# A change to a kernel

A Trainium2 kernel in raw Bass. Each change is traced through the code before it is run; then its result is given, and at the end why.

## The inputs

From the reference program:

~~~python
D_MODEL = 1024
BATCH = 1
SEQ = 512
DEPTH = 2
GRID_W = 64
CTX_LEN = 256
EPS = 1e-6
F32 = jnp.float32
N_EVEN = (DEPTH + 1) // 2
N_ODD = DEPTH // 2
SSD_HEADS = 16
SSD_HEAD_DIM = 64
SSD_INNER = SSD_HEADS * SSD_HEAD_DIM
SSD_GROUPS = 2
SSD_R = SSD_HEADS // SSD_GROUPS
SSD_STATE = 128
SSD_BC = SSD_GROUPS * SSD_STATE
SSD_CHUNK = 128
DT_MIN = 1e-3
DT_MAX = 1e-1
MLSTM_HEADS = 4
MLSTM_QK_DIM = 128
MLSTM_V_DIM = 256
MLSTM_QK = MLSTM_HEADS * MLSTM_QK_DIM
MLSTM_INNER = MLSTM_HEADS * MLSTM_V_DIM
MLSTM_CHUNK = 128
CONV_K = 3
CONV_CH = SSD_INNER + 2 * SSD_BC + 2 * MLSTM_QK
CONV_SPLITS = (SSD_INNER, SSD_BC, SSD_BC, MLSTM_QK, MLSTM_QK)
EVEN_SPLITS = (CONV_CH, SSD_INNER, MLSTM_INNER, MLSTM_INNER, 2 * SSD_HEADS, 2 * MLSTM_HEADS, 2 * MLSTM_HEADS)
EVEN_PROJ = sum(EVEN_SPLITS)
EVEN_MIX = SSD_INNER + MLSTM_INNER
ATT_HEAD_DIM = 64
SWA_HEADS = 8
SWA_KV_HEADS = 2
DENSE_HEADS = 8
DENSE_KV_HEADS = 2
WINDOW = 128
BLOCK = 128
ROPE_THETA = 10000.0
N_GROUPS = 4
~~~

The reference program's inputs, by name, type and shape:

~~~text
x: float32 [1, 512, 1024]
c: float32 [1, 1024]
ctx: float32 [1, 256, 1024]
c_ctx: float32 [1024]
ada_w: float32 [2, 1024, 6144]
ada_b: float32 [2, 6144]
norm1_w: float32 [2, 1024]
norm2_w: float32 [2, 1024]
ev_w_in: float32 [1, 1024, 5680]
ev_conv_w: float32 [1, 3, 2560]
ev_conv_b: float32 [1, 2560]
ev_dt_bias: float32 [1, 2, 16]
ev_a_log: float32 [1, 2, 16]
ev_d_skip: float32 [1, 16]
ev_ssd_norm_w: float32 [1, 1024]
ev_ig_bias: float32 [1, 2, 4]
ev_fg_bias: float32 [1, 2, 4]
ev_mlstm_norm_w: float32 [1, 1024]
ev_w_out: float32 [1, 2048, 1024]
od_w_in: float32 [1, 1024, 1536]
od_sink: float32 [1, 8]
od_q_norm_w: float32 [1, 64]
od_k_norm_w: float32 [1, 64]
od_w_out: float32 [1, 1024, 1024]
moe_w_group: float32 [2, 1024, 4]
moe_w_expert: float32 [2, 1024, 16]
moe_w_gate: float32 [2, 4, 4, 1024, 256]
moe_w_up: float32 [2, 4, 4, 1024, 256]
moe_w_down: float32 [2, 4, 4, 256, 1024]
final_norm_w: float32 [1024]
~~~

## The kernel

This version passes the check below. Parts that the changes do not touch are left out, as marked.

~~~python
from contextlib import ExitStack
import numpy as np
import concourse.bass as bass
from concourse import mybir
from concourse.alu_op_type import AluOpType as ALU
F32 = mybir.dt.float32
BF16 = mybir.dt.bfloat16
I32 = mybir.dt.int32
ACT = mybir.ActivationFunctionType
AX = mybir.AxisListType
P = 128
D = 1024
KD = D // P
# ... lines 14 to 31 left out
def wait_alone(eng, sem, value, passed):
    eng.wait_ge(sem, value)
    eng.sem_inc(passed, 1)
# ... lines 35 to 73 left out
def phase_front(kit):
    nc, A, consts, aT = kit.nc, kit.A, kit.consts, kit.aT
    with ExitStack() as st:
        sb = lambda n, s, d=F32: st.enter_context(nc.sbuf_tensor(f"fr_{n}", s, d))
        ps = lambda n, s: st.enter_context(nc.psum_tensor(f"fr_{n}", s, F32))
# ... lines 79 to 86 left out
        S = lambda n: kit.sem("fr_" + n)
# ... lines 88 to 92 left out
        ss_ready, rs_half, rs_ready, xn_ready, x_turned, act_out, dve_out = (
            S(n) for n in ("ss_ready", "rs_half", "rs_ready", "xn_ready", "x_turned", "act_out", "dve_out"))
# ... lines 95 to 115 left out
        def _(act):
# ... lines 117 to 139 left out
            for T in range(NT):
                act.wait_ge(x_turned, T + 1)
# ... lines 142 to 149 left out
        def _(dve):
# ... lines 151 to 161 left out
            for T in range(NT):
                dve.wait_ge(x_turned, T + 1)
# ... lines 164 to 175 left out
        def _(pe):
# ... lines 177 to 181 left out
            for T in range(NT):
# ... lines 183 to 188 left out
                last.then_inc(x_turned, 1)
# ... lines 190 to 202 left out
        last = nc.tensor.matmul(out[32 * j:32 * j + 32, :], ccol[:, k, :], w[:, j * BANK:(j + 1) * BANK],
                                start=(k == 0), stop=(k == KD - 1))
# ... lines 205 to 233 left out
    kit.w_tail = scope.enter_context(kit.nc.sbuf_tensor("ie_w_tail", [P, KD, TAILW], F32))
    kit.w_conv = [scope.enter_context(kit.nc.sbuf_tensor(f"ie_w_conv{h}", [P, KD, 2 * P], F32)) for h in range(2)]
    kit.tail_clear, kit.tail_loaded = kit.sem("ie_tail_clear"), kit.sem("ie_tail_loaded")
    kit.w_loaded = [kit.sem(f"ie_w_loaded{h}") for h in range(2)]
# ... lines 238 to 245 left out
    kit.clear_first, kit.load_first = clear_first, load_first
def phase_in_even(kit):
# ... lines 248 to 262 left out
    with ExitStack() as st:
# ... lines 264 to 293 left out
        S = lambda n: kit.sem("ie_" + n)
# ... lines 295 to 307 left out
        kit.z_stored = z_stored = [S(f"z_stored{s}") for s in range(4)]
# ... lines 309 to 325 left out
        def gates(dve, V, ch):
# ... lines 327 to 333 left out
            def chunks(x):
                return x[:, :].rearrange("r (t q) -> r t q", q=P)
# ... lines 336 to 346 left out
            dve.sem_inc(act_needs, 1)
# ... lines 348 to 391 left out
            ch(TT(chunks(r["f"]), sc["tot"][:, :].unsqueeze(2).to_broadcast([NDT, NT, P]), chunks(r["ac"]), ALU.subtract))
            ch(TT(chunks(g["bf"]), gc["min"][:, :].unsqueeze(2).to_broadcast([NML, NT, P]), chunks(g["M"]), ALU.subtract))
            ch(TT(chunks(g["bb"]), chunks(g["g"]), gc["end"][:, :].unsqueeze(2).to_broadcast([NML, NT, P]), ALU.subtract))
            ch(TT(gc["end2"][:, :], gc["min"][:, :], gc["end"][:, :], ALU.subtract))
            dve.sem_inc(act_needs, 1)
# ... lines 397 to 544 left out
        def _(pool):
# ... lines 546 to 568 left out
            for s in range(4):
                pool.sem_inc(stage_free[s], 1)
            kit.retire("fr_")
            for m in range(GROUPS):
# ... lines 573 to 575 left out
                if 2 <= m < GROUPS - 2:
                    pool.wait_ge(z_stored[(m - 2) % 4], (m - 2) // 4 * 16 + 16)
                    pool.sem_inc(stage_free[(m - 2) % 4], 1)
        @block.scalar
        def _(act):
# ... lines 581 to 615 left out
            for s in range(4):
                act.sem_inc(z_taken[s], 1)
            zvo_out(act)
        @block.vector
        def _(dve):
            V = nc.vector
            ch = Chain(dve, chain_v)
            for _n in range(2):
                dve.sem_inc(u_free, 1)
                dve.sem_inc(tok_ready, 1)
# ... lines 626 to 629 left out
            def taps(p):
                h = p % 2
                for t in range(2):
# ... lines 633 to 643 left out
                    dve.sem_inc(u_free, 1)
# ... lines 645 to 690 left out
    after = kit.room5[:, 2 * (NT + 1) * D:RING * SLOT]
    kit.room, kit.beside = after[:, 0:20 * TOK], after[:, 20 * TOK:20 * TOK + 2 * BANK]
# ... lines 693 to 699 left out
    kit.rc_tiles = {n: [part(*shape) for _d in range(2)] for n, shape in (
        ("bcq", (12, P)), ("xb", (SSD_HEADS * SSD_P + SSD_GROUPS * SSD_STATE,)), ("kt", (ML_HEADS, ML_QK)), ("v1", (ML_HEADS, ML_V + 1)),
        ("mt", (SSD_HEADS, P)), ("pt", (ML_HEADS, P)), ("qw", (ML_HEADS, P)))}
    kit.rc_loaded = {n: [kit.sem(f"rc_{n}_loaded{d}") for d in range(2)] for n in kit.rc_tiles}
# ... lines 704 to 713 left out
def phase_recurrent(kit):
# ... lines 715 to 725 left out
    with ExitStack() as st:
        sb = lambda n, s: st.enter_context(nc.sbuf_tensor(f"rc_{n}", s, F32))
        two = lambda n, s: [sb(f"{n}{d}", s) for d in range(2)]
        ps = lambda n, s: st.enter_context(nc.psum_tensor(f"rc_{n}", s, F32))
# ... lines 730 to 740 left out
        S = lambda n: kit.sem("rc_" + n)
# ... lines 742 to 750 left out
        y_last, kit.wr_loaded = S("y_last"), S("wr_loaded")
        first_skip, first_gated, first_squared, first_mean, first_root = (
            S(n) for n in ("first_skip", "first_gated", "first_squared", "first_mean", "first_root"))
        kit.first_loaded = first_loaded = S("first_loaded")
# ... lines 755 to 933 left out
        def _(pe):
            MM = nc.tensor.matmul
            def scores(n):
# ... lines 937 to 941 left out
                for g in range(SSD_GROUPS):
                    MM(ps_s[:, BANK + g * P:BANK + (g + 1) * P], bcq[d][:, g, :], bcq[d][:, 2 + g, :], start=True, stop=True)
                for h in range(ML_HEADS):
                    last = MM(ps_s[:, h * P:(h + 1) * P], bcq[d][:, 8 + h, :], bcq[d][:, 4 + h, :], start=True, stop=True)
                last.then_inc(scores_ready, 1)
            def step(n):
                d = n % 2
                if n >= 2:
# ... lines 950 to 953 left out
                    for g in range(SSD_GROUPS):
                        last = MM(ps_a[:, g * BANK:(g + 1) * BANK], bcq[d][:, 2 + g, :], hst[d][:, g * QUARTER:(g + 1) * QUARTER, :], start=True, stop=True)
# ... lines 956 to 961 left out
                    for h in range(ML_HEADS):
                        MM(ps_n[:, h, 0:NV1], qw[d][:, h, :], cst[d][:, h, :], start=True, stop=False)
# ... lines 964 to 969 left out
                for h in range(ML_HEADS):
                    last = MM(ps_n[:, h, 0:NV1], pt[d][:, h, :], v1[d][:, h, :], start=(n < 2), stop=True)
# ... lines 972 to 977 left out
                for h in range(SSD_HEADS):
                    if h % QUARTER == 0:
                        pe.wait_ge(mt_ready, n * SSD_GROUPS + h // QUARTER + 1)
                    last = MM(ps_a[:, h * SSD_P:(h + 1) * SSD_P], mt[d][:, h, :], xdt[d][:, h, :], start=True, stop=True)
# ... lines 982 to 988 left out
                for g in range(SSD_GROUPS):
                    last = MM(ps_a[:, g * BANK:(g + 1) * BANK], xb[d][:, HD + g * P:HD + (g + 1) * P], xde[d][:, g * QUARTER:(g + 1) * QUARTER, :], start=True, stop=True)
# ... lines 991 to 993 left out
                for h in range(ML_HEADS):
                    last = MM(ps_n[:, h, 0:NV1], kw[d][:, h, :], v1[d][:, h, :], start=True, stop=True)
# ... lines 996 to 1099 left out
def phase_out(kit, layer, sources, w_out, K, h_out):
# ... lines 1101 to 1110 left out
    with ExitStack() as st:
        sb = lambda n, s, d=F32: st.enter_context(nc.sbuf_tensor(f"po{layer}_{n}", s, d))
        ps = lambda n, s: st.enter_context(nc.psum_tensor(f"po{layer}_{n}", s, F32))
        w = kit.room5[:, 2 * (NT + 1) * D:RING * SLOT].rearrange("p (k d) -> p k d", d=D) if even else None
        gate, sc2, sh2 = ([sb(f"{n}{s}", [P, D]) for s in range(len(sources))] for n in ("gate", "sc2", "sh2"))
# ... lines 1116 to 1137 left out
        S = lambda n: kit.sem(f"po{layer}_" + n)
# ... lines 1139 to 1146 left out
        kit.t_stored = t_stored
# ... lines 1148 to 1197 left out
        def _(pool):
# ... lines 1199 to 1201 left out
            for s, (src, tile0, n_src, cond) in enumerate(sources):
                for dst, c, sem in ((gate[s], 2, gate_loaded[s]), (sc2[s], 4, mod_loaded[s]), (sh2[s], 3, mod_loaded[s])):
# ... lines 1204 to 1240 left out
        def _(act):
            ACTV = nc.scalar.activation
            def prepare(n):
# ... lines 1244 to 1255 left out
                act.sem_inc(ss_ready, 1)
# ... lines 1257 to 1297 left out
        def _(dve):
# ... lines 1299 to 1307 left out
            def scale(n, sums):
# ... lines 1309 to 1320 left out
                dve.sem_inc(in_free, 1)
# ... lines 1322 to 1324 left out
            def gates(n, c):
# ... lines 1326 to 1332 left out
                TT(n1[:, cols], ps_y[:, cols], gate[s][:, cols], ALU.mult).then_inc(gated, 1)
# ... lines 1334 to 1351 left out
            def fold_router():
                dve.wait_ge(cols_turned, 1)
                ch(V.tensor_copy(vcol[:, :, :].rearrange("p v k -> p (v k)"), ps_r[:, 32:32 + NV * KD]))
                dve.sem_inc(cols_out, 1)
# ... lines 1356 to 1362 left out
                dve.sem_inc(part_ready, 1)
            def take_shift():
                dve.wait_ge(part_summed, 1)
                ch(V.tensor_copy(shift[:, :, :].rearrange("p s n -> p (s n)"), ps_r[:, BANK - 20 * len(sources):BANK]))
                dve.sem_inc(cols_out, 1)
# ... lines 1368 to 1372 left out
            if even:
                dve.sem_inc(mix_ready, 1)
                dve.sem_inc(in_free, 1)
# ... lines 1376 to 1504 left out
NGRP, EPG, FF = 4, 4, 256
# ... lines 1506 to 1510 left out
class Places:
    def __init__(self, tiles, fixed, strips, order, ring):
# ... lines 1513 to 1517 left out
        self.last = {q: (len(self.items) - 1 - self.items[::-1].index(q)) // LANES for q in order}
# ... lines 1519 to 1521 left out
        self.before = {q: order[i - RING] if i >= RING else None for i, q in enumerate(order)}
        self.whole = ring[len(order) % RING]
        self.times = [len([q for q in order if self.slot[q] == s]) for s in range(RING)]
# ... lines 1525 to 1558 left out
def route_stage(kit, layer, tile0, N, st, ps_one, ps_two):
# ... lines 1560 to 1583 left out
    S = lambda n: kit.sem(f"rt{layer}_" + n)
    exp_asked, exp_given, chosen, counted, spread, placed, given, listed = (
        S(n) for n in ("exp_asked", "exp_given", "chosen", "counted", "spread", "placed", "given", "listed"))
    slots_ready, named, chain_v = S("slots_ready"), S("named"), S("chain_v")
    ids0_ready, hot0_ready, first_listed, first_ready, planned, weighed = (
        S(n) for n in ("ids0_ready", "hot0_ready", "first_listed", "first_ready", "planned", "weighed"))
    kit.planned, kit.weighed = planned, weighed
# ... lines 1591 to 1646 left out
    def vector(dve):
# ... lines 1648 to 1660 left out
        dve.sem_inc(exp_asked, 1)
# ... lines 1662 to 1673 left out
        dve.sem_inc(exp_asked, 1)
# ... lines 1675 to 1686 left out
        STT(kit.slots_in[:, 0:1], first[:, 1:2], float(P), first[:, 0:1], ALU.mult, ALU.add).then_inc(first_ready, 1)
# ... lines 1688 to 1692 left out
        dve.sem_inc(named, 1)
# ... lines 1694 to 1712 left out
            ch(TT(full[a][:, :, :], full[a][:, :, :], slots[:, :, :], ALU.mult))
            ch(RED(posf[:, :, a], full[a][:, :, :], AX.X, ALU.add))
        pos = posf[:, :, :].rearrange("p n a -> p (n a)")
        ch(TT(past[:, :, :], pos.unsqueeze(2).to_broadcast([P, NQ, NE]), tab[:, R_EDGE:R_EDGE + NE].unsqueeze(1).to_broadcast([P, NQ, NE]), ALU.is_ge))
        dve.sem_inc(spread, 1)
        ch(RED(reach[:, :], past[:, :, :], AX.X, ALU.add))
        ch(STT(row[:, :], reach[:, :], -float(P), pos, ALU.mult, ALU.add))
        TT(row_hot[:, :, :], tab[:, R_ROW:R_ROW + P].unsqueeze(1).to_broadcast([P, NQ, P]), row[:, :].unsqueeze(2).to_broadcast([P, NQ, P]), ALU.is_equal).then_inc(placed, 1)
        ch(TT(cmp[:, :, :], tab[:, R_NUM:R_NUM + MAXGEN].unsqueeze(2).to_broadcast([P, MAXGEN, NEXP]),
              end[:, :].unsqueeze(1).to_broadcast([P, MAXGEN, NEXP]), ALU.is_ge))
        ch(RED(cexp[:, :], cmp[:, :, :], AX.X, ALU.add))
        ch(TS(cexp[:, :], cexp[:, :], float(NEXP - 1), None, ALU.min))
        ch(V.tensor_copy(kit.plan[:, NEXP:NEXP + MAXGEN], cexp[:, :]))
        dve.wait_ge(listed, 1)
        ch(V.tensor_copy(sums[:, :, :], ps_list[:, 0:2 * NE].rearrange("p (a c) -> p a c", a=2)))
        ch(TT(split[:, :, :], sums[:, :, 0:NCK], sums[:, :, 1:NE], ALU.subtract))
        ch(STT(split[:, 0, :], split[:, 1, :], float(P), split[:, 0, :], ALU.mult, ALU.add))
        V.tensor_copy(kit.slots_in[:, 1:NCK], split[:, 0, 1:NCK]).then_inc(slots_ready, 1)
        ch(V.tensor_copy(kit.plan[:, NEXP + MAXGEN:NEXP + MAXGEN + 1], end[:, NEXP - 1:NEXP]))
        ch(V.tensor_copy(kit.pos[:, 0:N, :], posf[:, :, :]))
        dve.sem_inc(planned, 1)
    def weigh(dve):
        V = nc.vector
        TT, TS, RED = V.tensor_tensor, V.tensor_scalar, V.tensor_reduce
        ch = kit.route_chain
        dve.wait_ge(exp_given, 2)
        ch(RED(pg[:, :, 0], ex[:, :, :], AX.X, ALU.add))
        ch(TS(m1[:, :, :], e2[:, :, :], 1.0, None, ALU.add))
        ch(TT(pg[:, :, :], pg[:, :, :], m1[:, :, :], ALU.mult))
        ch(V.reciprocal(kit.wts[:, 0:N, 0:1], pg[:, :, :]))
        TT(kit.wts[:, 0:N, 1:2], kit.wts[:, 0:N, 0:1], e2[:, :, :], ALU.mult).then_inc(weighed, 1)
    return {"sync": sync, "gpsimd": gpsimd, "scalar": scalar, "tensor": tensor, "vector": vector, "weigh": weigh}
SLOT = 3 * KD * FF
def begin_weights(kit, layer):
    A = kit.A
    GU = 2 * KD * FF
    kit.wgu = [kit.slot[s][:, 0:GU].rearrange("p (c k f) -> p c k f", c=2, k=KD) for s in range(RING)]
    kit.wd = [kit.slot[s][:, GU:GU + FF // P * D].rearrange("p (k d) -> p k d", d=D) for s in range(RING)]
    kit.wgu_loaded, kit.wd_loaded = ([kit.sem(f"ex{layer}_{n}{j}") for j in range(RING)] for n in ("wgu_loaded", "wd_loaded"))
    kit.w_views = [A[n][layer].rearrange("g e (p k) f -> (g e) p k f", p=P) for n in ("moe_w_gate", "moe_w_up", "moe_w_down")]
    def load_c(sp, e, s, c):
        sp.dma_start(kit.wgu[s][:, c, :, :], kit.w_views[c][bass.ds(e, 1)].rearrange("a p k f -> p (a k) f")).then_inc(kit.wgu_loaded[s], 16)
    def load_gu(sp, e, s):
        for c in range(2):
            load_c(sp, e, s, c)
    def load_d(sp, e, s):
        sp.dma_start(kit.wd[s][:, :, :], kit.w_views[2][bass.ds(e, 1)].rearrange("a p k f -> p (a k) f")).then_inc(kit.wd_loaded[s], 16)
    kit.load_c, kit.load_gu, kit.load_d = load_c, load_gu, load_d
def load_early(kit, sp, layer, piece):
    q, c = piece // 3, piece % 3
    if c < 2:
        kit.load_c(sp, q, PLACES[layer].slot[q], c)
    else:
        kit.load_d(sp, q, PLACES[layer].slot[q])
def begin_experts(kit, layer, scope):
    nc = kit.nc
    kit.xg = [scope.enter_context(nc.sbuf_tensor(f"ex{layer}_xg{j}", [P, D], F32)) for j in range(2)]
    kit.x_loaded = [kit.sem(f"ex{layer}_x_loaded{j}") for j in range(2)]
    def gather_pass(pool, c):
        pool.indirect_dma_start(out=kit.xg[c % 2][:, :], out_offset=None, in_=kit.t,
                                in_offset=bass.IndirectOffsetOnAxis(ap=kit.slots_in[:, c:c + 1], axis=0)).then_inc(kit.x_loaded[c % 2], 16)
    kit.gather_pass = gather_pass
def phase_experts(kit, layer, tile0, N):
    nc, A, consts = kit.nc, kit.A, kit.consts
    places = PLACES[layer]
    NP = places.passes
    WHOLE = places.whole
    WB = NP % 2
    times, slot, nth = places.times, places.slot, places.nth
    held = [len([c for c in range(NP) if c % 2 == s]) for s in range(2)]
    with ExitStack() as st:
        sb = lambda n, s, d=F32: st.enter_context(nc.sbuf_tensor(f"ex{layer}_{n}", s, d))
        ps = lambda n, s: st.enter_context(nc.psum_tensor(f"ex{layer}_{n}", s, F32))
        two = lambda n, s, d=F32: [sb(f"{n}{j}", s, d) for j in range(2)]
        wgu, wd, xg = kit.wgu, kit.wd, kit.xg
        xT, hid, hT, y = two("xT", [P, KD, P]), two("hid", [P, FF]), two("hT", [P, FF // P, P]), two("y", [P, D])
        idx, root = sb("idx", [P, 1], I32), sb("root", [P, 1])
        ps_gu = [ps(f"ps_gu{j}", [P, 2, FF]) for j in range(2)]
        ps_h, ps_x, ps_d = ps("ps_h", [P, 2, FF]), ps("ps_x", [P, KD, P]), ps("ps_d", [P, D])
        S = lambda n: kit.sem(f"ex{layer}_" + n)
# ... lines 1793 to 1799 stand in the diff
        def chunks(eng):
            eng.wait_ge(kit.planned, 1)
            return eng.value_load(kit.plan[0:1, NEXP + MAXGEN:NEXP + MAXGEN + 1], min_val=1, max_val=MAXGEN)
        @block.sync
        def _(sp):
            route["sync"](sp)
            for i, (q, part) in enumerate(places.loads):
                e = sp.value_load(kit.plan[0:1, q:q + 1], min_val=0, max_val=NEXP - 1)
                if part == 0:
                    sp.wait_ge(gu_ready, places.last[places.before[q]] + 1)
                    kit.load_gu(sp, e, slot[q])
                else:
                    sp.wait_ge(d_ready, places.last[places.before[q]] + 1)
                    kit.load_d(sp, e, slot[q])
                if i == 9:
                    if layer == 0:
                        kit.load_odd_small(sp)
                    else:
                        kit.load_final(sp)
            sp.wait_ge(d_ready, places.ends[WHOLE] + 1)
            sp.sem_inc(whole_free, 1)
            with sp.Fori(0, chunks(sp)) as i:
                e = sp.value_load(kit.plan[0:1, bass.ds(i + NEXP, 1)], min_val=0, max_val=NEXP - 1)
# ... lines 1823 to 1828 stand in the diff
                kit.load_odd(sp)
            else:
                kit.final["sync"](sp)
# ... lines 1832 to 1847 stand in the diff
                for t in range(NT - CT):
                    kit.gather_final(pool, t)
        @block.tensor
        def _(pe):
            MM, TR = nc.tensor.matmul, nc.tensor.transpose
            def turn_x(c, s, loaded):
                pe.wait_ge(x_loaded[s], loaded)
                for k in range(KD):
                    last = TR(ps_x[:, k, :], xg[s][:, k * P:(k + 1) * P], consts[:, 0:P])
                last.then_inc(x_turned, 1)
            def turn_pass(c):
                if c:
                    pe.wait_ge(xT_act, c)
                    if c > 1:
                        pe.wait_ge(xT_dve, c - 1)
                turn_x(c, c % 2, c // 2 * 16 + 16)
            def gate_up(c):
                s = c % 2
                pe.wait_ge(xT_act, c + 1)
                if c:
                    pe.wait_ge(xT_dve, c)
                mine = places.items[c * LANES:(c + 1) * LANES]
                for q in sorted(set(mine)):
                    if places.first[q] == c:
                        pe.wait_ge(wgu_loaded[slot[q]], 32 * nth[q])
                for k in range(KD):
                    for j, q in enumerate(mine):
                        rows = slice(j * LANE, (j + 1) * LANE)
                        last = MM(ps_gu[s][rows, :, :], xT[s][:, k, rows], wgu[slot[q]][:, :, k, :], start=(k == 0), stop=(k == KD - 1))
                last.then_inc(gu_ready, 1)
            def turn_h(c, s):
                pe.wait_ge(hid_ready, c + 1)
                for k in range(FF // P):
                    last = TR(ps_h[:, s, k * P:(k + 1) * P], hid[s][:, k * P:(k + 1) * P], consts[:, 0:P])
                last.then_inc(h_turned, 1)
            def down(c):
                s = c % 2
                mine = places.items[c * LANES:(c + 1) * LANES]
                for q in sorted(set(mine)):
                    if places.first[q] == c:
                        pe.wait_ge(wd_loaded[slot[q]], 16 * nth[q])
                pe.wait_ge(hT_ready, c + 1)
                if c:
                    if layer == 0:
                        pe.wait_ge(y_act, c)
                    pe.wait_ge(y_dve, c)
                for h in range(2):
                    for k in range(FF // P):
                        for j, q in enumerate(mine):
                            rows = slice(j * LANE, (j + 1) * LANE)
# ... lines 1898 to 1903 stand in the diff
            turn_pass(1)
# ... lines 1905 to 1924 stand in the diff
                if layer == 0:
                    pe.wait_ge(y_act, i + NP)
                pe.wait_ge(y_dve, i + NP)
                for h in range(2):
                    for k in range(FF // P):
                        last = MM(ps_d[:, h * BANK:(h + 1) * BANK], hT[WB][:, k, :], wd[WHOLE][:, k, h * BANK:(h + 1) * BANK],
                                  start=(k == 0), stop=(k == FF // P - 1))
# ... lines 1932 to 1937 stand in the diff
                act.wait_ge(x_turned, c + 1)
                half = KD if whole else KD // 2
                nc.scalar.copy(xT[s][:, 0:half, :], ps_x[:, 0:half, :]).then_inc(xT_act, 1)
            def gate(c, s):
                act.wait_ge(gu_ready, c + 1)
                nc.scalar.activation(hid[s][:, :].rearrange("p (k q) -> p k q", q=P), ps_gu[s][:, 0, :].rearrange("p (q k) -> p k q", q=P), ACT.Silu).then_inc(silu_ready, 1)
            def give(c, s, stored):
                act.wait_ge(d_ready, c + 1)
                if layer == 0:
                    if stored is not None:
                        act.wait_ge(y_stored[s], stored)
                    nc.scalar.copy(y[s][:, 0:BANK], ps_d[:, 0:BANK]).then_inc(y_act, 1)
                    act.wait_ge(y_act, c + 1)
                act.wait_ge(y_dve, c + 1)
                act.dma_start(kit.y[bass.ds(c * P, P), :], y[s][:, :]).then_inc(y_stored[s], 16)
            route["scalar"](act)
            take_x(0, 0, whole=True)
# ... lines 1955 to 1973 stand in the diff
            if layer:
                kit.final["scalar"](act)
        @block.vector
        def _(dve):
            V = nc.vector
            def take_x(c, s):
                dve.wait_ge(x_turned, c + 1)
                V.tensor_copy(xT[s][:, KD // 2:KD, :], ps_x[:, KD // 2:KD, :]).then_inc(xT_dve, 1)
            def gate(c, s):
                turned = hid[s][:, :].rearrange("p (k q) -> p k q", q=P)
                dve.wait_ge(silu_ready, c + 1)
                V.tensor_tensor(turned, turned, ps_gu[s][:, 1, :].rearrange("p (q k) -> p k q", q=P), ALU.mult).then_inc(hid_ready, 1)
            def take_h(c, s):
                dve.wait_ge(h_turned, c + 1)
                V.tensor_copy(hT[s][:, :, :], ps_h[:, s, :].rearrange("p (k q) -> p k q", q=P)).then_inc(hT_ready, 1)
            def give(c, s, stored):
                dve.wait_ge(d_ready, c + 1)
                if stored is not None:
                    dve.wait_ge(y_stored[s], stored)
                if layer == 0:
                    V.tensor_copy(y[s][:, BANK:D], ps_d[:, BANK:D]).then_inc(y_dve, 1)
                else:
                    V.tensor_tensor(y[s][:, :], ps_d[:, :], kit.fgate[:, :], ALU.mult).then_inc(y_dve, 1)
            route["vector"](dve)
            gate(0, 0)
            take_x(1, 1)
            route["weigh"](dve)
# ... lines 2001 to 2017 stand in the diff
    nc, A = kit.nc, kit.A
    sb = lambda n, s: scope.enter_context(nc.sbuf_tensor(f"fn_{n}", s, F32))
    kit.fx, kit.fgate, kit.fw = sb("x", [P, NT - CT, D]), sb("gate", [P, D]), sb("w", [P, D])
    over = kit.room5[:, 2 * SLOT:4 * SLOT].rearrange("p (a t d) -> p a t d", a=3, d=D)
    kit.fya, kit.fyb, kit.fxn = over[:, 0, :, :], over[:, 1, :, :], over[:, 2, :, :]
    kit.fx_loaded, kit.frow_loaded = kit.sem("fn_x_loaded"), kit.sem("fn_row_loaded")
    kit.fya_loaded, kit.fyb_loaded = ([kit.sem(f"fn_{n}{t}") for t in range(NT - CT)] for n in ("ya_loaded", "yb_loaded"))
    def load_first(sp):
        sp.dma_start(kit.fgate[:, :], kit.mod[0, 11 * D:12 * D].partition_broadcast(P)).then_inc(kit.frow_loaded, 16)
        sp.dma_start(kit.fw[:, :], A["final_norm_w"].partition_broadcast(P)).then_inc(kit.frow_loaded, 16)
    def load_rows(sp):
        sp.dma_start(kit.fx[:, :, :], kit.h_mid[CTX:TOK, :].rearrange("(t p) d -> p t d", p=P)).then_inc(kit.fx_loaded, 16)
    def gather_rows(pool, t):
        for a, (dst, loaded) in enumerate(((kit.fya, kit.fya_loaded), (kit.fyb, kit.fyb_loaded))):
            pool.indirect_dma_start(out=dst[:, t, :], out_offset=None, in_=kit.y,
                                    in_offset=bass.IndirectOffsetOnAxis(ap=kit.pos[:, t, a:a + 1], axis=0)).then_inc(loaded[t], 16)
    kit.load_final_row, kit.load_final, kit.gather_final = load_first, load_rows, gather_rows
def last_stage(kit, st):
    nc = kit.nc
    N = NT - CT
    x, fw = kit.fx, kit.fw
    sb = lambda n, s: st.enter_context(nc.sbuf_tensor(f"fn_{n}", s, F32))
    ya, yb, xn = kit.fya, kit.fyb, kit.fxn
    junk, ss, rs = sb("junk", [P, D]), sb("ss", [P, N]), sb("rs", [P, N])
    S = lambda n: kit.sem("fn_" + n)
    ya_loaded, yb_loaded = kit.fya_loaded, kit.fyb_loaded
    first_scaled, summed, h_ready, squared, mean_ready, rs_ready, xn_ready, stored, warm = (
        S(n) for n in ("first_scaled", "summed", "h_ready", "squared", "mean_ready", "rs_ready", "xn_ready", "stored", "warm"))
    def scalar(act):
        ACTV = nc.scalar.activation
        def scale_first(t):
            act.wait_ge(ya_loaded[t], 16)
            ACTV(ya[:, t, :], ya[:, t, :], ACT.Copy, scale=kit.wts[:, t, 0:1]).then_inc(first_scaled, 1)
        def square(t):
            act.wait_ge(h_ready, t + 1)
            if t:
                act.wait_ge(squared, t)
            ACTV(junk[:, :], x[:, t, :], ACT.Square, accum_out=ss[:, t:t + 1]).then_inc(squared, 1)
            act.wait_ge(mean_ready, 2 * t + 2)
            nc.scalar.sqrt(rs[:, t:t + 1], ss[:, t:t + 1]).then_inc(rs_ready, 1)
        nc.scalar.sqrt(junk[:, 0:1], kit.wts[:, 0, 0:1]).then_inc(warm, 1)
        act.wait_ge(warm, 1)
        scale_first(0)
        for t in range(N):
            if t + 1 < N:
                scale_first(t + 1)
            square(t)
    def vector(dve):
        V = nc.vector
        TT, TS, STT = V.tensor_tensor, V.tensor_scalar, V.scalar_tensor_tensor
        def add(t):
            dve.wait_ge(first_scaled, t + 1)
            dve.wait_ge(yb_loaded[t], 16)
            STT(ya[:, t, :], yb[:, t, :], kit.wts[:, t, 1:2], ya[:, t, :], ALU.mult, ALU.add).then_inc(summed, 1)
            dve.wait_ge(summed, t + 1)
            if t == 0:
                dve.wait_ge(kit.fx_loaded, 16)
            TT(x[:, t, :], x[:, t, :], ya[:, t, :], ALU.add).then_inc(h_ready, 1)
        def norm(t):
            dve.wait_ge(squared, t + 1)
            TS(ss[:, t:t + 1], ss[:, t:t + 1], 1.0 / D, EPS, ALU.mult, ALU.add).then_inc(mean_ready, 1)
            dve.wait_ge(mean_ready, 2 * t + 1)
            V.reciprocal(ss[:, t:t + 1], ss[:, t:t + 1]).then_inc(mean_ready, 1)
            dve.wait_ge(rs_ready, t + 1)
            STT(xn[:, t, :], x[:, t, :], rs[:, t:t + 1], fw[:, :], ALU.mult, ALU.mult).then_inc(xn_ready, 1)
        for t in range(N):
            add(t)
            if t:
                norm(t - 1)
        norm(N - 1)
    def sync(sp):
        for t in range(N):
            sp.wait_ge(xn_ready, t + 1)
            sp.dma_start(kit.out[0][t * P:(t + 1) * P, :], xn[:, t, :]).then_inc(stored, 16)
        sp.wait_ge(stored, 16 * N)
    kit.final = {"scalar": scalar, "vector": vector, "sync": sync}
HD, HEADS, KVH = 64, 8, 2
QKV = 1536
HALF_W = 768
NR = HEADS + KVH
# ... lines 2098 to 2106 left out
def begin_in_odd(kit, scope):
    nc, A = kit.nc, kit.A
    sb = lambda n, s: scope.enter_context(nc.sbuf_tensor(f"io_{n}", s, F32))
    kit.od_w = kit.room5[:, 2 * SLOT:4 * SLOT].rearrange("p (k n) -> p k n", n=QKV)
    kit.odd_slots = (2, 3)
    kit.wn_row, kit.rope = sb("wn_row", [P, 2, HD]), sb("rope", [P, NT - CT, NROPE])
    kit.cya, kit.cyb = [sb("ya0", [P, D])], [sb("yb0", [P, D])]
    kit.cx, kit.cgate = [sb(f"x{j}", [P, D]) for j in range(3)], [sb(f"gate{s}", [P, D]) for s in range(2)]
    S = lambda n: kit.sem("io_" + n)
    kit.od_loaded, kit.small_loaded, kit.gate_loaded = [S(f"od_loaded{c}") for c in range(3)], S("small_loaded"), S("gate_loaded")
    kit.cx_loaded, kit.cy_loaded = ([S(f"{n}{j}") for j in range(3)] for n in ("cx_loaded", "cy_loaded"))
# ... lines 2118 to 2134 left out
    def gather_rows(pool, n):
        for a, dst in enumerate((kit.cya, kit.cyb)):
            pool.indirect_dma_start(out=dst[n % 3][:, :], out_offset=None, in_=kit.y,
                                    in_offset=bass.IndirectOffsetOnAxis(ap=kit.pos[:, n, a:a + 1], axis=0)).then_inc(kit.cy_loaded[n % 3], 16)
    kit.load_odd_small, kit.load_odd_later, kit.gather_odd = load_small, load_later, gather_rows
    kit.load_odd = load_first
def phase_in_odd(kit):
    nc, A, consts, proj, qT, kT = kit.nc, kit.A, kit.consts, kit.proj, kit.qT, kit.kT
    w, wn_row, rope, x, gate = kit.od_w, kit.wn_row, kit.rope, kit.cx, kit.cgate
    RING = len(x)
    with ExitStack() as st:
        sb = lambda n, s, d=F32: st.enter_context(nc.sbuf_tensor(f"io_{n}", s, d))
        ps = lambda n, s: st.enter_context(nc.psum_tensor(f"io_{n}", s, F32))
# ... lines 2148 to 2163 left out
        S = lambda n: kit.sem("io_" + n)
# ... lines 2165 to 2212 left out
        def _(pe):
            MM, TR = nc.tensor.matmul, nc.tensor.transpose
            def turn_x(n):
                pe.wait_ge(xn_ready, n + 1)
                if n:
                    pe.wait_ge(act_out, n)
                    pe.wait_ge(dve_out, n)
                for k in range(KD):
                    last = TR(ps_x[:, k, :], xn[n % RING][:, k * P:(k + 1) * P], consts[:, 0:P])
                last.then_inc(turned, 1)
            def product(c, T, n):
# ... lines 2224 to 2234 left out
                for k in range(KD):
                    lhsT = aT[T % 2][:, k, :]
                    if c == KV:
                        if T < CT and k == KD // 2:
                            turn_x(T + 1)
                        last = MM(ps_kv(T)[:, :].rearrange("p (a n) -> p a n", a=2), lhsT,
                                  w[:, k, :].rearrange("p (a n) -> p a n", a=2)[:, :, 512:768], start=(k == 0), stop=(k == KD - 1))
                    else:
                        at = 0 if c == QS else HALF_W
                        last = MM(ps_w[c][:, :], lhsT, w[:, k, at:at + 512], start=(k == 0), stop=(k == KD - 1))
# ... lines 2245 to 2259 left out
            turn_x(0)
            for T in range(NT):
# ... lines 2262 to 2264 left out
                if CT <= T < NT - 1:
                    turn_x(T + 1)
# ... lines 2267 to 2272 left out
        def _(act):
# ... lines 2274 to 2290 left out
            def take_x(n):
                cond = 1 if n < CT else 0
                act.wait_ge(turned, n + 1)
                for k in range(KD // 2):
                    last = ACTV(aT[n % 2][:, k, :], ps_x[:, k, :], ACT.Identity, scale=kit.scale1[:, cond, 1, k:k + 1],
                                bias=kit.mcol[:, cond, 1, 0, k:k + 1])
                last.then_inc(act_out, 1)
            norm(0)
            scale_first(1)
            take_x(0)
            norm(1)
            for T in range(NT):
                if T < CT:
                    take_x(T + 1)
# ... lines 2305 to 2311 left out
                if CT <= T < NT - 1:
                    take_x(T + 1)
# ... lines 2314 to 2325 left out
        def _(dve):
# ... lines 2327 to 2330 left out
            def norm(n):
# ... lines 2332 to 2336 left out
                TT(ya[j][:, :], ya[j][:, :], gate[s][:, :], ALU.mult).then_inc(summed, 1)
# ... lines 2338 to 2343 left out
            def take_x(n):
                cond = 1 if n < CT else 0
                dve.wait_ge(turned, n + 1)
                for k in range(KD // 2, KD):
                    last = TS(aT[n % 2][:, k, :], ps_x[:, k, :], kit.scale1[:, cond, 1, k:k + 1],
                              kit.mcol[:, cond, 1, 0, k:k + 1], ALU.mult, ALU.add)
                last.then_inc(dve_out, 1)
# ... lines 2351 to 2392 left out
            take_x(0)
# ... lines 2394 to 2396 left out
            for T in range(NT):
                if T < CT:
                    take_x(T + 1)
                if T + 2 < NT:
                    norm(T + 2)
                if CT <= T < NT - 1:
                    take_x(T + 1)
                rotate(T)
            take_k(NT - 1)
def phase_attention(kit):
# ... lines 2407 to 2418 left out
    with ExitStack() as st:
        sb = lambda n, s, d=F32: st.enter_context(nc.sbuf_tensor(f"at_{n}", s, d))
        ps = lambda n, s: st.enter_context(nc.psum_tensor(f"at_{n}", s, F32))
# ... lines 2422 to 2431 left out
        S = lambda n: kit.sem("at_" + n)
# ... lines 2433 to 2474 left out
        def _(pe):
            MM, TR = nc.tensor.matmul, nc.tensor.transpose
# ... lines 2477 to 2484 left out
            def scores(g):
# ... lines 2486 to 2496 left out
                for a, b, key in parts:
                    for u in range(2):
                        rows = slice(u * HD, (u + 1) * HD)
                        last = MM(ps_s[u][:, a:b], qT[rows, i, kind * 4 + j, :], key[rows, :], start=True, stop=True)
# ... lines 2501 to 2510 left out
            def weigh(b, part):
# ... lines 2512 to 2519 left out
                for t in part:
                    for u in range(2):
                        at = kind * HALF_W + 640 + u * HD
                        last = MM(ps_o[u * HD:(u + 1) * HD, :], proj[:, tiles[t], at:at + HD], pT[b % 2][u][:, t, :, :].rearrange("p j q -> p (j q)"),
# ... lines 2524 to 2530 left out
            def spread_rec(b):
# ... lines 2532 to 2535 left out
                for j in range(4):
                    last = MM(bank[:, j * P:(j + 1) * P], sel[:, j, :, :].rearrange("k u x -> k (u x)"), rec_t[:, :], start=True, stop=True)
# ... lines 2538 to 2662 left out
def program(nc, A, out):
    with ExitStack() as stack:
        kit = Kit(nc, A, out, stack)
        kit.mod = kit.dram("mod", [2, DEPTH * 6 * D])
        kit.feat, kit.tokc, kit.zvo = kit.dram("feat", [NCH, P, TOK]), kit.dram("tokc", [TOK, CONV_CH]), kit.dram("zvo", [TOK, ZVO])
        kit.ac_rows, kit.M_rows, kit.w_rows = kit.dram("ac_rows", [NDT, TOK]), kit.dram("M_rows", [NML, TOK]), kit.dram("w_rows", [NML, TOK])
        kit.cd_rows, kit.sd_rows = kit.dram("cd_rows", [NDT, NT]), kit.dram("sd_rows", [NML, NT])
        kit.h_mid, kit.h_next, kit.t = (kit.dram(n, [TOK, D]) for n in ("h_mid", "h_next", "t"))
        kit.y = kit.dram("y", [MAXCH * P, D])
        kit.logits, kit.wts = kit.keep("logits", [P, NT, 20]), kit.keep("wts", [P, NT, 2])
        kit.pos, kit.plan = kit.keep("pos", [P, NT, 2], I32), kit.keep("plan", [P, NEXP + MAXGEN + 1], I32)
        kit.slots_in = kit.keep("slots_in", [P, NCK], I32)
        kit.tab, kit.strict_b, kit.ones_b = kit.keep("tab", [P, NROUTE]), kit.keep("strict_b", [P, P], BF16), kit.keep("ones_b", [P, P], BF16)
        kit.wr = kit.keep("wr", [P, KD, 20])
        kit.room5 = kit.keep("room5", [P, RING * SLOT])
        kit.slot = [kit.room5[:, s * SLOT:(s + 1) * SLOT] for s in range(RING)]
# ... lines 2679 to 2741 left out
~~~

## The check

Each version is built for the chip and then run in the instruction-level simulator with its race detector on. The run must end, and the outputs must be finite and agree with the reference within bounds. A version can fail by a data race, a semaphore race, a deadlock, NaN or inf, wrong values, a read of memory that it has not written, or a refusal by the build. The simulator fills memory that was never written with NaN and refuses most reads of bytes that still belong to an earlier tile.

## Change 1, to the kernel above

~~~diff
--- before.py
+++ after.py
@@ -1793,7 +1793,6 @@
         passed, whole_free = S("passed"), S("whole_free")
         route = route_stage(kit, layer, tile0, N, st, ps_d[:, 0:BANK], ps_d[:, BANK:D])
         wgu_loaded, wd_loaded, x_loaded, y_stored = kit.wgu_loaded, kit.wd_loaded, kit.x_loaded, [S(f"y_stored{j}") for j in range(2)]
-        all_stored = S("all_stored")
         idx_ready, gu_ready, silu_ready, hid_ready, x_turned, xT_act, xT_dve, h_turned, hT_ready, d_ready, y_act, y_dve = (
             S(n) for n in ("idx_ready", "gu_ready", "silu_ready", "hid_ready", "x_turned", "xT_act", "xT_dve", "h_turned", "hT_ready", "d_ready", "y_act", "y_dve"))
         block = st.enter_context(nc.Block())
@@ -1823,6 +1822,7 @@
                 sp.wait_ge(whole_free, i + 1)
                 kit.load_gu(sp, e, WHOLE)
                 kit.load_d(sp, e, WHOLE)
+            sp.sem_inc(wgu_loaded[WHOLE], 32)
             if layer == 0:
                 for s in kit.odd_slots:
                     sp.wait_ge(d_ready, places.ends[s] + 1)
@@ -1832,16 +1832,18 @@
         @block.gpsimd
         def _(pool):
             route["gpsimd"](pool)
-            for c in range(2, NP):
+            for c in range(2, NP + 1):
                 pool.wait_ge(x_turned, c - 1)
                 kit.gather_pass(pool, c)
-            with pool.Fori(0, chunks(pool)) as i:
-                pool.wait_ge(x_turned, i + NP)
-                nc.gpsimd.tensor_copy(idx[:, :], kit.slots_in[:, bass.ds(i + NP, 1)]).then_inc(idx_ready, 1)
+            n = chunks(pool)
+            with pool.Fori(0, n) as i:
+                pool.wait_ge(x_turned, i + (NP + 1))
+                nc.gpsimd.tensor_copy(idx[:, :], kit.slots_in[:, bass.ds(i + (NP + 1), 1)]).then_inc(idx_ready, 1)
                 wait_alone(pool, idx_ready, i + 1, passed)
                 pool.indirect_dma_start(out=xg[WB][:, :], out_offset=None, in_=kit.t,
                                         in_offset=bass.IndirectOffsetOnAxis(ap=idx[:, 0:1], axis=0)).then_inc(x_loaded[WB], 16)
-            pool.wait_ge(all_stored, 1)
+            wait_alone(pool, y_stored[WB], n * 16 + held[WB] * 16, passed)
+            pool.wait_ge(y_stored[1 - WB], held[1 - WB] * 16)
             if layer == 0:
                 kit.gather_odd(pool, 0)
             else:
@@ -1898,6 +1900,13 @@
                             last = MM(ps_d[rows, h * BANK:(h + 1) * BANK], hT[s][:, k, rows], wd[slot[q]][:, k, h * BANK:(h + 1) * BANK],
                                       start=(k == 0), stop=(k == FF // P - 1))
                 last.then_inc(d_ready, 1)
+            def whole_gate_up(i):
+                pe.wait_ge(xT_act, i + (NP + 1))
+                pe.wait_ge(xT_dve, i + NP)
+                pe.wait_ge(wgu_loaded[WHOLE], i * 32 + (times[WHOLE] * 32 + 32))
+                for k in range(KD):
+                    last = MM(ps_gu[WB][:, :, :], xT[WB][:, k, :], wgu[WHOLE][:, :, k, :], start=(k == 0), stop=(k == KD - 1))
+                last.then_inc(gu_ready, 1)
             kit.turn_first = lambda: turn_pass(0)
             route["tensor"](pe)
             gate_up(0)
@@ -1905,20 +1914,13 @@
             for c in range(NP):
                 if c + 1 < NP:
                     gate_up(c + 1)
+                else:
+                    whole_gate_up(0)
                 turn_h(c, c % 2)
-                if c + 2 < NP:
+                if c + 2 <= NP:
                     turn_pass(c + 2)
                 down(c)
             with pe.Fori(0, chunks(pe)) as i:
-                pe.wait_ge(xT_act, i + NP)
-                pe.wait_ge(xT_dve, i + (NP - 1))
-                turn_x(None, WB, i * 16 + (held[WB] * 16 + 16))
-                pe.wait_ge(xT_act, i + (NP + 1))
-                pe.wait_ge(xT_dve, i + NP)
-                pe.wait_ge(wgu_loaded[WHOLE], i * 32 + (times[WHOLE] * 32 + 32))
-                for k in range(KD):
-                    last = MM(ps_gu[WB][:, :, :], xT[WB][:, k, :], wgu[WHOLE][:, :, k, :], start=(k == 0), stop=(k == KD - 1))
-                last.then_inc(gu_ready, 1)
                 turn_h(i + NP, WB)
                 pe.wait_ge(wd_loaded[WHOLE], i * 16 + (times[WHOLE] * 16 + 16))
                 pe.wait_ge(hT_ready, i + (NP + 1))
@@ -1932,6 +1934,10 @@
                 last.then_inc(d_ready, 1)
                 pe.wait_ge(d_ready, i + (NP + 1))
                 pe.sem_inc(whole_free, 1)
+                pe.wait_ge(xT_act, i + (NP + 1))
+                pe.wait_ge(xT_dve, i + NP)
+                turn_x(None, WB, i * 16 + (held[WB] * 16 + 32))
+                whole_gate_up(i + 1)
         @block.scalar
         def _(act):
             def take_x(c, s, whole=False):
@@ -1955,19 +1961,14 @@
             gate(0, 0)
             take_x(1, 1)
             for c in range(NP):
-                if c + 1 < NP:
-                    gate(c + 1, (c + 1) % 2)
-                if c + 2 < NP:
+                gate(c + 1, (c + 1) % 2)
+                if c + 2 <= NP:
                     take_x(c + 2, c % 2)
                 give(c, c % 2, c // 2 * 16 if c >= 2 else None)
-            n = chunks(act)
-            with act.Fori(0, n) as i:
-                take_x(i + NP, WB)
-                gate(i + NP, WB)
+            with act.Fori(0, chunks(act)) as i:
                 give(i + NP, WB, i * 16 + held[WB] * 16)
-            wait_alone(act, y_stored[WB], n * 16 + held[WB] * 16, passed)
-            act.wait_ge(y_stored[1 - WB], held[1 - WB] * 16)
-            act.sem_inc(all_stored, 1)
+                take_x(i + (NP + 1), WB)
+                gate(i + (NP + 1), WB)
             act.wait_ge(kit.weighed, 1)
             if layer == 0:
                 nc.scalar.sqrt(root[:, :], kit.wts[:, 0, 0:1])
@@ -2001,17 +2002,16 @@
             if layer:
                 dve.wait_ge(kit.frow_loaded, 32)
             for c in range(NP):
-                if c + 1 < NP:
-                    gate(c + 1, (c + 1) % 2)
+                gate(c + 1, (c + 1) % 2)
                 take_h(c, c % 2)
-                if c + 2 < NP:
+                if c + 2 <= NP:
                     take_x(c + 2, c % 2)
                 give(c, c % 2, c // 2 * 16 if c >= 2 else None)
             with dve.Fori(0, chunks(dve)) as i:
-                take_x(i + NP, WB)
-                gate(i + NP, WB)
                 take_h(i + NP, WB)
                 give(i + NP, WB, i * 16 + held[WB] * 16)
+                take_x(i + (NP + 1), WB)
+                gate(i + (NP + 1), WB)
             if layer:
                 kit.final["vector"](dve)
 def begin_final(kit, scope):
~~~

### Trace

1. Hunks, in order.
 - Semaphores: `all_stored` goes.
 - sync: `sp.sem_inc(wgu_loaded[WHOLE], 32)` is added after the Fori.
 - gpsimd: the static gathers reach pass NP. The loop moves one pass on (`slots_in` column i+NP+1, `idx`, `xg[WB]`, `x_turned`). Pool itself now waits on both `y_stored`.
 - tensor: new `whole_gate_up` (`ps_gu[WB]`, `xT[WB]`, `wgu[WHOLE]`). It is called once with 0 before `down(NP-1)`, then with i+1 at the end of each trip. `turn_x` also moves to the trip's end, with load constant 32.
 - scalar and vector: gate and take_x of pass NP move before the loop. The loop does give (on vector after take_h) before take_x and gate of i+NP+1. The `y_stored` waits leave scalar.

2. Gathers and turns. With NP even, WB=0 and `held[WB]`=NP/2. With NP odd, WB=1 and held is again NP//2. `turn_pass(NP)` waits for NP//2\*16+16, the gather of pass NP. Trip 0 waits held\*16+32, pass NP+1; trip n-1 waits held\*16+16n+16, pass NP+n. Pool issues NP in the static loop and NP+1..NP+n in the Fori, so the extra turn has its load. The pool waits `x_turned` >= i+NP+1, which means pass NP+i has left `xg[WB]`. Counts agree, and no wait is left short.

3. `idx` reuse. Trip i+1 writes `idx` after `x_turned` >= i+NP+2. That turn waited for the gather of pass NP+i+1, which read `idx`. The next copy is ordered behind it.

4. Is `slots_in` column NP+n in bounds? The highest column is NP+n, against NP+n-1 before. NCK is left out, so the margin at n=MAXGEN cannot be formed. `slots_in[:, 1:NCK]` is written before `slots_ready`, so a column inside NCK is written. This stays unresolved.

5. `xT[WB]` and `ps_x`. `take_x(NP+1)` writes `xT[WB]`, which `whole_gate_up(0)` read. Scalar ran `gate(NP)` first, waiting `gu_ready` >= NP+1; vector's `gate(NP)` waits `silu_ready` >= NP+1, which follows it. PE rewrites `ps_x` after `xT_act` >= i+NP+1 and `xT_dve` >= i+NP, exactly pass NP+i's copies. Both buffers are guarded.

6. `ps_gu[WB]` and `hid[WB]`. `whole_gate_up(0)` replaces pass NP-2, whose gate was met by `turn_h(NP-2)` waiting `hid_ready` >= NP-1. In trip i, `turn_h(i+NP)` waits `hid_ready` >= i+NP+1 before `whole_gate_up(i+1)`. Writing `hid[WB]` again needs `gu_ready` >= i+NP+2. That is a later PE matmul than the transposes of `hid`, and the Trainium skill's TensorE page has matmuls complete in program order. No overlap there.

7. Can `whole_gate_up(0)` deadlock before `down(NP-1)`? The sync engine loads WHOLE after `d_ready` >= `places.ends[WHOLE]`+1. At that point PE has finished down(0..NP-2), so `d_ready` is NP-1. The load starts if `ends[WHOLE]` <= NP-2. WHOLE is the slot next in the ring after the order, so its occupant is RING entries before the end. The Places tables are left out, but this points away from the last pass. No deadlock shows on the printed lines.

8. The weight semaphore. Let B = `times[WHOLE]*32`. Each sync trip i issues `load_gu`, two DMAs adding 16 each, so real load i brings the count to B+32(i+1). `whole_gate_up(i)` waits for `i * 32 + (times[WHOLE] * 32 + 32)`, the same value. PE calls it for 0..n. Index n has no load, and the added 32 is meant for it. The totals balance, at B+32(n+1).

9. When does the added 32 land? In trip n-1 sync waits `whole_free` >= n, issues `load_gu` and `load_d`, leaves the loop and runs `sp.sem_inc(wgu_loaded[WHOLE], 32)`. Between them there is no wait on `wgu_loaded`. A DMA start only queues the transfer. The Trainium skill's DMA page puts about 2 µs of fixed cost, mostly the write receipt, before completion is signalled. The last two loads are therefore still in flight when the plain increment runs.

10. Take n=1. The slot's earlier loads leave B. Sync issues load 0 and adds 32 at once, so the count is B+32 with no byte of load 0 guaranteed. `whole_gate_up(0)` waits exactly B+32. The wait can be met by the engine increment instead of the two DMA increments. For n=3 the same holds at `whole_gate_up(2)`: it waits B+96, load 1 left B+64, and the added 32 reaches B+96 while load 2 moves. Every n has this case at index n-1.

11. Does another line order them? The other waits in `whole_gate_up` are on `xT_act` and `xT_dve`, which concern x only. `whole_free` orders the load after the previous down, not the increment after the load. `wd_loaded` is waited later and covers `wd`. Nothing closes it. After the early pass PE reads `wgu[WHOLE]` while the DMA writes it, so a data race follows from the same wait.

12. Output side. Pool waits `y_stored[WB]` >= n\*16+held\*16 and the other at `held[1-WB]*16`, the same totals scalar used. Scalar's give in trip i waits i\*16+held\*16 before writing `y[WB]`, and both engines keep that. The final gathers follow all stores.

13. The extra `whole_gate_up(n)` reads `wgu[WHOLE]` after `down` of the last trip. Layer 1's gathers write room5 slots 2 and 3 behind the stores only. If WHOLE were one of those, the dummy read would be unordered with them. The ring is left out, so this is only possible.

14. Ranking: step 10's wait is certain to have two unordered sources for its value in layer 0, for every n, before the possible cases of steps 4 and 13. The data race on the weights is its consequence. The forecast is a semaphore race on `wgu_loaded[WHOLE]`.

Verdict before the run: it fails with a semaphore race (chance of passing: 6 in 100).

### Result

The version failed with a semaphore race.

~~~text
SemaphoreRace: PE (I-6617) waits for semaphore $155 ex0_wgu_loaded4_147 >= 128, which can be met by SP (I-5557) (incremented it to 112), SP (I-5558) (incremented it to 128) and also by SP (I-5562) (incremented it to 160): on hardware the wait may pass after either.
~~~

## Trying a fix

Step 10 found this: the message is layer 0's `whole_gate_up` wait at 128, met by the load increments 112 and 128 or by the 32 of `sp.sem_inc`, counted as 160. That increment can be ordered after the last loads' completion, by a wait on SP.

~~~diff
--- before.py
+++ after.py
@@ -1818,9 +1818,11 @@
             sp.wait_ge(d_ready, places.ends[WHOLE] + 1)
             sp.sem_inc(whole_free, 1)
-            with sp.Fori(0, chunks(sp)) as i:
+            n = chunks(sp)
+            with sp.Fori(0, n) as i:
                 e = sp.value_load(kit.plan[0:1, bass.ds(i + NEXP, 1)], min_val=0, max_val=NEXP - 1)
                 sp.wait_ge(whole_free, i + 1)
                 kit.load_gu(sp, e, WHOLE)
                 kit.load_d(sp, e, WHOLE)
+            sp.wait_ge(wgu_loaded[WHOLE], n * 32 + times[WHOLE] * 32)
             sp.sem_inc(wgu_loaded[WHOLE], 32)
             if layer == 0:
~~~

SP now waits for every real load of `wgu[WHOLE]`, so the added 32 follows all increments that PE's wait for index n-1 counts; index n counts it too. Those loads need only `whole_free`, never the added 32, so no cycle forms. The new wait uses `n` after the loop, as Pool's does. Left over are steps 4 and 13: the extra column, and layer 1's slot. The message's slot 4 lies outside `kit.odd_slots`, which favours passing. Chance of passing: 82 in 100.

The patched version passed the check.

The run confirms that `sp.wait_ge(wgu_loaded[WHOLE], n * 32 + times[WHOLE] * 32)` cures the race in the simulator; the patched version was not run on a chip. It gives up an overlap: `kit.load_odd` now waits behind the last gate and up loads. "Those loads need only `whole_free`" is false: `d_ready` and `kit.planned` also stand before them, though no cycle results. Steps 4 and 13 are not proven in general.

## Why change 1 failed

An increment that a wait does not count is safe if ordered after that wait, or after the increments it counts; the added 32 followed neither. Before the change only DMAs raised `wgu_loaded[WHOLE]`, and each trip's loads waited on `whole_free`, raised behind PE's earlier wait. A chip is exposed too: the Trainium skill's DMA page lets only the full count show landed data. Change 1 was not run on a chip.

The trace in hindsight. The forecast of a semaphore race was right. Steps 9 and 10 decided it: no wait before the added 32, and a value reachable by either source. Step 9's "therefore still in flight" is too strong: nothing guarantees that the loads have landed, but the message lists both load increments below the plain one, so in that run they were counted first. Step 8's balanced totals hold. Step 1's "The `y_stored` waits leave scalar" is false as written: only the two waits after the loop leave, and `give` keeps its `act.wait_ge(y_stored[s], stored)` in layer 0. Step 12's sentence on scalar's give likewise holds for layer 0 only; in layer 1 scalar neither waits there nor writes `y`. Step 13's doubt is about layer 1, whose slot is not printed; the name `ex0_wgu_loaded4` shows only that in layer 0 WHOLE is slot 4, outside slots 2 and 3. Steps 4, 7 and 13 rested on left-out lines. The patched version keeps all three arrangements and passed, which clears them for the simulated run only. The data race named in step 11 as a consequence is not in the patched version, since its increment comes after the gate and up loads have landed.

To carry over. When a pipelined loop gets an extra trailing pass and a plain increment is added to stand in for its missing DMA, check each wait on that semaphore that does not count this increment: the increment must be ordered after that wait, or after the increments which the wait counts. Balanced totals alone do not show it.
